# A change to a kernel

A Trainium2 kernel in Tile for eight cores. Each change is traced through the code before it is run; then its result is given, and at the end why.

## The inputs

From the reference program:

~~~python
D_MODEL = 1024
BATCH = 1
SEQ = 2048
DEPTH = 1
CONV_WIDTH = D_MODEL
CONV_GROUPS = 8
CONV_KERNEL = 31
SGU_WIDTH = D_MODEL
SGU_HEADS = 8
SGU_HEAD_DIM = SGU_WIDTH // SGU_HEADS
CHUNK = 128
EPS = 1e-6
OFF_A_VAL = 0
OFF_A_GLU = OFF_A_VAL + CONV_WIDTH
OFF_A_SILU = OFF_A_GLU + CONV_WIDTH
OFF_B_U = OFF_A_SILU + CONV_WIDTH
OFF_B_V = OFF_B_U + SGU_WIDTH
OFF_B_SILU = OFF_B_V + SGU_WIDTH
OFF_G_A = OFF_B_SILU + SGU_WIDTH
OFF_G_B = OFF_G_A + D_MODEL
IN_COLS = OFF_G_B + D_MODEL
kernel_name = "hybrid_conformer_conv_gmlp_adaln"
_first_inputs = setup_float32
_narrow_inputs = setup_float32
~~~

The reference program's inputs, by name, type and shape, before any split over the cores:

~~~text
x: bfloat16 [1, 2048, 1024]
c: bfloat16 [1, 1024]
w_ada: bfloat16 [1, 1024, 3072]
b_ada: bfloat16 [1, 3072]
g_pre: bfloat16 [1, 1024]
w_in: bfloat16 [1, 1024, 8192]
conv_w: bfloat16 [1, 31, 1024]
conv_b: bfloat16 [1, 1024]
conv_ln_g: bfloat16 [1, 1024]
conv_ln_b: bfloat16 [1, 1024]
w_conv_out: bfloat16 [1, 1024, 1024]
sgu_ln_g: bfloat16 [1, 1024]
sgu_ln_b: bfloat16 [1, 1024]
w_sgu: bfloat16 [1, 8, 128, 128]
b_sgu: bfloat16 [1, 8, 128]
w_sgu_out: bfloat16 [1, 1024, 1024]
w_o: bfloat16 [1, 1024, 1024]
g_final: bfloat16 [1024]
~~~

## The kernel

This version passes the check below.

~~~python
import concourse.bass as bass
from concourse import mybir
from concourse.libnrt import PhysicalAddress, get_dma_mask_from_physical, logical_to_physical_core_id
from concourse.masks import make_identity
AF = mybir.ActivationFunctionType
ALU = mybir.AluOpType
BF = mybir.dt.bfloat16
F32 = mybir.dt.float32
I32 = mybir.dt.int32
P = 128
KO = 8
T = 256
H = 32
NT = T + H
AW = 290
RW = 284
EPS = 1e-6
GROUPS = [list(range(8))]
def input_shard_spec():
    c = ("core_a", "core_b", "hbm")
    return {"w_ada": (None, None, c), "b_ada": (None, c)}
def kernel(tc, ins, outs):
    nc = tc.nc
    out = outs[0][0]
    pid = nc.sync.partition_id()
    pidv = nc.vector.partition_id()
    SYNC = mybir.DependencyInfo(mybir.DependencyClass.Sync, mybir.DependencyReason.DATA)
    def rsqrt(pool, v, name):
        shp = list(v.shape)
        yi = pool.tile(shp, I32, name=name + "_y")
        t = pool.tile(shp, F32, name=name + "_t")
        nc.vector.tensor_scalar(yi[:], v[:].bitcast(I32), 1, None, ALU.logical_shift_right)
        nc.vector.tensor_scalar(yi[:], yi[:], -1.0, float(0x5F3759DF), ALU.mult, ALU.add)
        yf = yi[:].bitcast(F32)
        for it in range(3):
            nc.vector.tensor_mul(t[:], yf, yf)
            nc.vector.scalar_tensor_tensor(out=t[:], in0=t[:], scalar=-0.5, in1=v[:], op0=ALU.mult, op1=ALU.mult)
            o = v[:] if it == 2 else yf
            nc.vector.scalar_tensor_tensor(out=o, in0=t[:], scalar=1.5, in1=yf, op0=ALU.add, op1=ALU.mult)
    with (
        tc.sbuf_pool(name="const", bufs=1) as cp,
        tc.sbuf_pool(name="work", bufs=1) as wk,
        tc.sbuf_pool(name="w", bufs=12) as wp,
        tc.tile_pool(name="dr", bufs=1, space=bass.MemoryType.DRAM) as dp,
        tc.psum_pool(name="mm", bufs=6) as pp,
        tc.psum_pool(name="sm", bufs=2) as sp,
        tc.manual_schedule(engines={mybir.EngineType.PE}),
    ):
        def after(d, other, reason="order"):
            tc.add_manual_dep(d.ins, other.ins.name, SYNC, reason=reason)
            return d
        c8 = cp.tile([KO, P], BF, name="c8")
        nc.scalar.dma_start(out=c8[:], in_=ins["c"].rearrange("a (ko p) -> (a ko) p", p=P))
        wada = cp.tile([P, KO, 384], BF, name="wada")
        wav = ins["w_ada"][0].rearrange("(ko p) n -> p ko n", p=P)
        for ks in (slice(0, 3), slice(3, 8)):
            nc.sync.dma_start(out=wada[:, ks, :], in_=wav[:, ks, :])
        x = ins["x"][0]
        xh = cp.tile([H, 1024], BF, name="xh")
        xo = cp.tile([P, 2, 1024], BF, name="xo")
        for t in range(2):
            nc.sync.dma_start(out=xo[:, t, :], in_=x[bass.ds(pid * T + t * P, P), :])
        nc.sync.dma_start(out=xh[:], in_=x[bass.ds(((pid + 7) & 7) * T + (T - H), H), :])
        bada = cp.tile([1, 384], BF, name="bada")
        nc.scalar.dma_start(out=bada[:], in_=ins["b_ada"][:, :])
        GPRE, CB, CLG, CLB = range(4)
        rows = cp.tile([32, P], BF, name="rows")
        def load_row(eng, i, nm):
            eng.dma_start(out=rows[8 * i:8 * i + 8, :], in_=ins[nm].rearrange("a (ko p) -> (a ko) p", p=P))
        load_row(nc.scalar, GPRE, "g_pre")
        w_in = ins["w_in"][0].rearrange("(ko p) n -> p ko n", p=P)
        def load_w(src, c0, dep=None):
            t = wp.tile([P, KO, 256], BF, name="wchunk")
            d = nc.sync.dma_start(out=t[:], in_=src[:, :, c0:c0 + 256])
            if dep is not None:
                after(d, dep, "gather of mod first")
            return t
        with tc.manual_schedule(engines={mybir.EngineType.DVE, mybir.EngineType.Activation}):
            warm = cp.tile([P, 512], BF, name="warm")
            nc.vector.memset(warm[:], 0.0)
            epst = cp.tile([P, 1], F32, name="epst")
            nc.vector.memset(epst[:], EPS)
            tl = cp.tile([P, 1], F32, name="tl")
            nc.scalar.activation(tl[:], epst[:], AF.Sqrt)
            ident = cp.tile([P, P], BF, name="ident")
            make_identity(nc, ident[:])
            ms = cp.tile([P, 3], F32, name="ms")
            nc.vector.memset(ms[:], 1.0)
            onec = cp.tile([P, P], BF, name="onec")
            nc.vector.memset(onec[:], 1.0)
            mtab = cp.tile([P, 8], F32, name="mtab")
            nc.vector.memset(mtab[:], 1.0)
            nc.vector.memset(mtab[:, 0:1], 0.0)
            maskh = cp.tile([P, 1], F32, name="maskh")
            nc.vector.tensor_copy(maskh[:], mtab[:, bass.ds(pidv, 1)])
            identf = cp.tile([8, 8], F32, name="identf")
            nc.vector.tensor_copy(identf[:], ident[0:8, 0:8])
            tri = cp.tile([P, P], BF, name="tri")
            nc.gpsimd.affine_select(out=tri[:], in_=onec[:], compare_op=ALU.is_ge, fill=0.0, base=0,
                                    pattern=[[1, P]], channel_multiplier=-1)
            for i, nm in ((CB, "conv_b"), (CLG, "conv_ln_g"), (CLB, "conv_ln_b")):
                load_row(nc.gpsimd, i, nm)
            cw = wk.tile([P, 1024], BF, name="cw")
            nc.gpsimd.memset(cw[:], 0.0)
            for j in range(4):
                n = 8 if j < 3 else 7
                nc.gpsimd.dma_start(out=cw[32 * j:32 * j + n, :], in_=ins["conv_w"][0][j::4, :])
            wps = sp.tile([P, 512], F32, name="wps", tag="small")
            def keep_warm(n):
                for _ in range(n):
                    nc.tensor.matmul(wps[:], lhsT=warm[:, 0:P], rhs=warm[:], start=True, stop=True)
            keep_warm(6)
            cps_ = sp.tile([P, KO], BF, name="cps_", tag="small")
            nc.tensor.transpose(cps_[:], c8[:], ident[0:8, 0:8])
            cT = cp.tile([P, KO], BF, name="cT")
            nc.vector.tensor_copy(cT[:], cps_[:])
            mps = sp.tile([1, 384], F32, name="mps", tag="small")
            for ko in range(KO):
                nc.tensor.matmul(mps[:], lhsT=cT[:, ko:ko + 1], rhs=wada[:, ko, :],
                                 start=(ko == 0), stop=(ko == KO - 1))
            mrow = cp.tile([1, 384], F32, name="mrow")
            madd = nc.vector.tensor_add(mrow[:], mps[:], bada[:])
            gpp = sp.tile([P, KO], BF, name="gpp", tag="small")
            nc.tensor.transpose(gpp[:], rows[0:8, :], ident[0:8, 0:8])
            wps = sp.tile([P, 512], F32, name="wps", tag="small")
            keep_warm(10)
            j0 = wk.tile([P, 1024], BF, name="j0", tag="T8")
            nc.scalar.activation(j0[:], xo[:, 0, :], AF.Square, accum_out=ms[:, 0:1])
            j1 = wk.tile([P, 1024], BF, name="j1", tag="T3")
            nc.vector.scalar_tensor_tensor(out=j1[:], in0=xo[:, 1, :], scalar=1.0, in1=xo[:, 1, :],
                                           op0=ALU.mult, op1=ALU.mult, accum_out=ms[:, 1:2])
            gpre = cp.tile([P, KO], F32, name="gpre")
            nc.vector.tensor_copy(gpre[:], gpp[:])
            jh = wk.tile([H, 1024], BF, name="jh", tag="T9")
            nc.scalar.activation(jh[:], xh[:], AF.Square, accum_out=ms[0:H, 2:3])
            std = cp.tile([P, 3], F32, name="std")
            nc.scalar.activation(std[:], ms[:], AF.Sqrt, bias=epst[:], scale=1.0 / 1024.0)
            rstd = cp.tile([P, 3], F32, name="rstd")
            nc.vector.reciprocal(rstd[:], std[:])
            xn = wk.tile([P, 2, 1024], BF, name="xn", tag="T1")
            xhn = wk.tile([H, 1024], BF, name="xhn", tag="T4")
            for q in range(2):
                qs = slice(512 * q, 512 * q + 512)
                nc.vector.tensor_scalar(xn[:, 0, qs], xo[:, 0, qs], rstd[:, 0:1], None, ALU.mult)
                nc.scalar.activation(xn[:, 1, qs], xo[:, 1, qs], AF.Identity, scale=rstd[:, 1:2])
                nc.vector.tensor_scalar(xhn[:, qs], xh[:, qs], rstd[0:H, 2:3], None, ALU.mult)
            mall = cp.tile([8, 384], F32, name="mall")
            tp = [pp.tile([P, 3, NT], BF, name=f"tp{q}", tag="mm") for q in range(3)]
            tps = [tp[ko // 3][:, ko % 3, :] for ko in range(KO)]
            def x_transposes(kos):
                for ko in kos:
                    ks = slice(ko * P, (ko + 1) * P)
                    for t in range(2):
                        nc.tensor.transpose(tps[ko][:, H + t * P:H + (t + 1) * P], xn[:, t, ks], ident[:])
            x_transposes(range(KO))
            for ko in range(KO):
                nc.tensor.transpose(tps[ko][:, 0:H], xhn[:, ko * P:(ko + 1) * P], ident[0:H, 0:H])
        with tc.collective(replica_groups=GROUPS, shared_outs=[mall[:]], sems=1) as cc:
            (recv,) = cc.sems
            inc = cc.remote_dma_broadcast_einops(mall[:], mrow[:], remote_sem=recv, repeat="R p f -> S (R p) f")
            cc.wait_inc(recv, inc, acquire=[mall[:]])
        modp = sp.tile([P, 24], F32, name="modp", tag="small")
        for m in range(3):
            nc.tensor.transpose(modp[:, m::3], mall[:, m * P:(m + 1) * P], identf[:])
        keep_warm(1)
        shift = cp.tile([P, KO], F32, name="shift")
        nc.scalar.copy(shift[:], modp[:, 0:8])
        sc = cp.tile([P, KO], F32, name="sc")
        nc.vector.scalar_tensor_tensor(out=sc[:], in0=modp[:, 8:16], scalar=1.0, in1=gpre[:],
                                       op0=ALU.add, op1=ALU.mult)
        hT = cp.tile([P, KO, NT], BF, name="hT")
        for ko in range(KO):
            if ko not in (1, 3, 6):
                hlast = nc.vector.tensor_scalar(hT[:, ko, :], tps[ko], sc[:, ko:ko + 1], shift[:, ko:ko + 1],
                                                ALU.mult, ALU.add)
            else:
                nc.scalar.activation(hT[:, ko, :], tps[ko], AF.Identity, bias=shift[:, ko:ko + 1],
                                     scale=sc[:, ko:ko + 1])
        tg = cp.tile([P, 1], F32, name="tg")
        nc.scalar.activation(tg[:], hT[:, 6, 0:1], AF.Gelu)
        WT = wk.tile([P, 32, 32], BF, name="WT")
        after(nc.vector.transpose(WT[:].rearrange("p b m -> p (b m)"), cw[:]), hlast)
        E = cp.tile([P, 32], BF, name="E")
        after(nc.vector.tensor_add(E[:], ident[:, 0:32], ident[:, 32:64]), hlast)
        nc.vector.tensor_add(E[:], E[:], ident[:, 64:96])
        nc.vector.tensor_add(E[:], E[:], ident[:, 96:128])
        pair = {}
        for n in (64, 32):
            pair[n] = cp.tile([P, P], F32, name=f"pair{n}")
            for j in range(P // n):
                if n == 64:
                    after(nc.vector.tensor_add(pair[n][:, 64 * j:64 * j + 64], ident[:, 0:64], ident[:, 64:128]), hlast)
                else:
                    nc.vector.tensor_copy(pair[n][:, 32 * j:32 * j + 32], E[:])
        nc.vector.tensor_scalar(E[:], E[:], 0.5, None, ALU.mult)
        Rt = []
        tanhs = []
        for hf in range(2):
            a = wk.tile([P, 4, AW], BF, name="a", bufs=2)
            nc.gpsimd.memset(a[:, :, NT:AW], 0.0)
            for q in range(2):
                wg = load_w(w_in, 1024 + 512 * hf + 256 * q, madd if hf or q else None)
                wv = load_w(w_in, 512 * hf + 256 * q, madd)
                pss = [pp.tile([P, NT], F32, name=f"gv{k}", tag="mm") for k in range(4)]
                order = [(k, ko) for k in range(4) for ko in range(KO)]
                if not (hf or q):
                    order.sort(key=lambda o: (o[0] == 3, o[1], o[0]))
                for k, ko in order:
                    i, w = k // 2, (wg, wv)[k % 2]
                    nc.tensor.matmul(pss[k][:], lhsT=w[:, ko, i * P:(i + 1) * P], rhs=hT[:, ko, :],
                                     start=(ko == 0), stop=(ko == KO - 1))
                for i in range(2):
                    g = 2 * q + i
                    gp, vp = pss[2 * i:2 * i + 2]
                    th = wk.tile([P, NT], F32, name="th", bufs=2)
                    tanhs.append(nc.scalar.activation(th[:], gp[:], AF.Tanh, scale=0.5))
                    nc.vector.scalar_tensor_tensor(out=a[:, g, 0:NT], in0=th[:], scalar=1.0, in1=vp[:],
                                                   op0=ALU.add, op1=ALU.mult)
            nc.vector.tensor_scalar(a[:, :, 0:H], a[:, :, 0:H], maskh[:], None, ALU.mult)
            ad = dp.tile([512, AW], BF, name=f"ad{hf}")
            nc.gpsimd.dma_start(out=ad[:].rearrange("(g c) u -> c g u", c=P), in_=a[:])
            R = wk.tile([P, 16, RW], BF, name=f"R{hf}", tag=f"E{1 + hf}")
            for j in range(4):
                nc.gpsimd.dma_start(out=R[32 * j:32 * j + 32, :, :],
                                    in_=ad[:].rearrange("(b c) u -> c b u", c=32)[:, :, 2 + j:2 + j + RW])
            Rt.append(R)
        wsg = wk.tile([P, 8, P], BF, name="wsg")
        after(nc.gpsimd.dma_start(out=wsg[:], in_=ins["w_sgu"][0].rearrange("h t s -> t h s")), tanhs[1])
        bsr = wk.tile([1, 8, P], BF, name="bsr")
        after(nc.gpsimd.dma_start(out=bsr[:], in_=ins["b_sgu"][:, :, :]), tanhs[1])
        slg = wk.tile([P, 1024], BF, name="slg")
        slb = wk.tile([P, 1024], BF, name="slb")
        after(nc.gpsimd.dma_start(out=slg[:], in_=ins["sgu_ln_g"][0, :].partition_broadcast(P)), tanhs[1])
        after(nc.gpsimd.dma_start(out=slb[:], in_=ins["sgu_ln_b"][0, :].partition_broadcast(P)), tanhs[1])
        gfin = {}
        for n in (64, 32):
            gfin[n] = cp.tile([P, 8 * n], BF, name=f"gfin{n}")
            for j in range(P // n):
                after(nc.gpsimd.dma_start(out=gfin[n][n * j:n * j + n, :],
                                          in_=ins["g_final"][8 * n * j:8 * n * j + 8 * n].partition_broadcast(n)),
                      tanhs[7])
        vps = sp.tile([P, 32], BF, name="vps", tag="small")
        nc.tensor.transpose(vps[:], rows[:], ident[0:32, 0:32])
        vec = cp.tile([P, 4, KO], F32, name="vec")
        nc.vector.tensor_copy(vec[:].rearrange("p v k -> p (v k)"), vps[:])
        gv = wk.tile([P, 2, 1024], BF, name="gv", tag="T9")
        st = wk.tile([P, 2, 2, 6], F32, name="st")
        for hf in range(2):
            wv = [load_w(w_in, 4096 + 512 * hf + 256 * q) for q in range(2)]
            for t in range(2):
                vp = pp.tile([P, 512], F32, name="vp2", tag="mm")
                for q in range(2):
                    for ko in range(KO):
                        nc.tensor.matmul(vp[:, 256 * q:256 * q + 256], lhsT=hT[:, ko, H + t * P:H + (t + 1) * P],
                                         rhs=wv[q][:, ko, :], start=(ko == 0), stop=(ko == KO - 1))
                nc.scalar.activation(gv[:, t, 512 * hf:512 * (hf + 1)], vp[:], AF.Gelu)
                nc.vector.bn_stats(st[:, t, hf, :], gv[:, t, 512 * hf:512 * (hf + 1)])
        wsT = wk.tile([P, 8, P], BF, name="wsT")
        for hh in range(2):
            tp = sp.tile([P, 4, P], BF, name="wtp", tag="small")
            for i in range(4):
                nc.tensor.transpose(tp[:, i, :], wsg[:, hh * 4 + i, :], ident[:])
            nc.vector.tensor_mul(wsT[:, hh * 4:hh * 4 + 4, :], tp[:], tri[:].unsqueeze(1).broadcast_to([P, 4, P]))
        mv = wk.tile([P, 2, 2], F32, name="mv")
        vn = wk.tile([P, 2, 1024], BF, name="vn", tag="T7")
        for t in range(2):
            nc.vector.bn_aggr(mv[:, t, :], st[:, t, :, :].rearrange("p a b -> p (a b)"))
        rv = wk.tile([P, 2], F32, name="rv")
        nc.vector.tensor_scalar(rv[:], mv[:, :, 1], EPS, None, ALU.add)
        rsqrt(wk, rv, "rv")
        for t in range(2):
            nc.vector.tensor_scalar(vn[:, t, :], gv[:, t, :], mv[:, t, 0:1], rv[:, t:t + 1],
                                    ALU.subtract, ALU.mult)
            nc.vector.tensor_mul(vn[:, t, :], vn[:, t, :], slg[:])
            nc.vector.tensor_add(vn[:, t, :], vn[:, t, :], slb[:])
        def proj(c0, func, dst, scale=1.0, part=range(4)):
            for q in part:
                w = load_w(w_in, c0 + 256 * q)
                ps = pp.tile([P, 2, T], F32, name="ps", tag="mm")
                for i in range(2):
                    cs = slice(i * P, (i + 1) * P)
                    for ko in range(KO):
                        nc.tensor.matmul(ps[:, i, :], lhsT=w[:, ko, cs], rhs=hT[:, ko, H:NT],
                                         start=(ko == 0), stop=(ko == KO - 1))
                act = nc.scalar.activation(dst[:, 2 * q:2 * q + 2, :], ps[:], func, scale=scale)
            return act
        gu = wk.tile([P, KO, T], BF, name="gu", tag="T3")
        proj(3072, AF.Gelu, gu)
        mallb = cp.tile([8, 384], BF, name="mallb")
        nc.vector.tensor_copy(mallb[:], mall[:])
        gate = cp.tile([P, 1024], BF, name="gate")
        for hf in range(2):
            gp = pp.tile([P, 512], F32, name="gtp", tag="mm")
            for R_, c0, n, o in (((5, 128, 256, 0), (6, 0, 256, 256)), ((6, 256, 128, 0), (7, 0, 384, 128)))[hf]:
                nc.tensor.matmul(gp[:, o:o + n], lhsT=ident[0:8, R_:R_ + 1].broadcast_to([8, P]),
                                 rhs=mallb[:, c0:c0 + n], start=True, stop=True)
            nc.vector.tensor_scalar(gate[:, 512 * hf:512 * hf + 512], gp[:], 0.5, None, ALU.mult)
        sz = wk.tile([P, KO, T], BF, name="sz", tag="T4")
        proj(5120, AF.Silu, sz, part=(0, 1))
        sg = wk.tile([P, KO, T], BF, name="sg", tag="T5")
        YB = wk.tile([P, KO, T], BF, name="YB")
        for h in range(8):
            s_ps = pp.tile([P, 2, P], F32, name="sps", tag="mm")
            for t in range(2):
                nc.tensor.matmul(s_ps[:, t, :], lhsT=vn[:, t, h * P:(h + 1) * P], rhs=wsT[:, h, :],
                                 start=True, stop=False)
                nc.tensor.matmul(s_ps[:, t, :], lhsT=onec[0:1, :], rhs=bsr[0:1, h, :], start=False, stop=True)
            nc.vector.tensor_mul(sg[:, h, :], s_ps[:].rearrange("p a b -> p (a b)"), gu[:, h, :])
        proj(5120, AF.Silu, sz, part=(2, 3))
        for q in range(4):
            nc.vector.tensor_mul(YB[:, 2 * q:2 * q + 2, :], sg[:, 2 * q:2 * q + 2, :], sz[:, 2 * q:2 * q + 2, :])
        Wd = wk.tile([P, 32, 8, 32], BF, name="Wd", tag="E0")
        for q in range(16):
            bs = slice(2 * q, 2 * q + 2)
            eng = nc.gpsimd if q % 8 < 3 else nc.vector
            eng.tensor_tensor(Wd[:, bs, :, :], WT[:, bs, 0:8].unsqueeze(3).broadcast_to([P, 2, 8, 32]),
                              E[:].unsqueeze(1).unsqueeze(1).broadcast_to([P, 2, 8, 32]), ALU.mult)
        y = wk.tile([P, KO, T], BF, name="y", tag="T1")
        ysq = wk.tile([P, KO, T], BF, name="ysq", tag="T8")
        ydone = []
        for g in range(KO):
            cps = pp.tile([P, T], F32, name="cps", tag="mm")
            R = Rt[g // 4]
            for m in range(8):
                for i in range(4):
                    nc.tensor.matmul(cps[32 * i:32 * i + 32, :], lhsT=Wd[:, 4 * g + i, m, :],
                                     rhs=R[:, (4 * g + i) % 16, 4 * m:4 * m + T],
                                     start=(m == 0), stop=(m == 7), tile_position=(0, 32 * i))
            ydone.append(nc.vector.tensor_scalar(y[:, g, :], cps[:], vec[:, CB, g:g + 1], None, ALU.add))
            nc.scalar.activation(ysq[:, g, :], cps[:], AF.Square, bias=vec[:, CB, g:g + 1])
        wo = wk.tile([P, KO, 1024], BF, name="wo")
        wov = ins["w_o"][0].rearrange("(ko p) n -> p ko n", p=P)
        for j in range(4):
            after(nc.gpsimd.dma_start(out=wo[:, :, 256 * j:256 * j + 256], in_=wov[:, :, 256 * j:256 * j + 256]),
                  ydone[2 * j])
        for j in range(4):
            cs = slice(256 * j, 256 * j + 256)
            nc.gpsimd.tensor_tensor(wo[:, :, cs], wo[:, :, cs], gate[:, cs].unsqueeze(1).broadcast_to([P, KO, 256]),
                                    ALU.mult)
        sza = wk.tile([P, KO, T], BF, name="sza", tag="T4")
        proj(2048, AF.Silu, sza)
        stp = sp.tile([P, 2, 2], F32, name="stp", tag="small")
        for t in range(2):
            for k, src in enumerate((y, ysq)):
                for g in range(KO):
                    nc.tensor.matmul(stp[:, t, k:k + 1], lhsT=src[:, g, t * P:(t + 1) * P], rhs=onec[:, 0:1],
                                     start=(g == 0), stop=(g == KO - 1))
        sts = wk.tile([P, 2, 2], F32, name="sts")
        nc.vector.tensor_scalar(sts[:], stp[:], 1.0 / 1024.0, None, ALU.mult)
        var = wk.tile([P, 2], F32, name="var")
        nc.vector.tensor_mul(var[:], sts[:, :, 0], sts[:, :, 0])
        nc.vector.tensor_sub(var[:], sts[:, :, 1], var[:])
        nc.vector.tensor_scalar(var[:], var[:], 0.0, EPS, ALU.max, ALU.add)
        rsqrt(wk, var, "var")
        dg = wk.tile([P, 2, 2, P], BF, name="dg")
        for t in range(2):
            nc.vector.tensor_scalar(dg[:, 0, t, :], ident[:], sts[:, t, 0:1], None, ALU.mult)
            nc.vector.tensor_scalar(dg[:, 1, t, :], ident[:], var[:, t:t + 1], None, ALU.mult)
        sB = wk.tile([P, KO, T], BF, name="sB", tag="T5")
        sA = wk.tile([P, KO, T], BF, name="sA", tag="T3")
        proj(7168, AF.Tanh, sB, 0.5, (0, 1))
        bps = sp.tile([P, 2, T], F32, name="bps", tag="small")
        for k in range(2):
            nc.tensor.matmul(bps[:, k, :], lhsT=onec[:], rhs=dg[:, k, :, :].rearrange("p t c -> p (t c)"),
                             start=True, stop=True)
        proj(7168, AF.Tanh, sB, 0.5, (2, 3))
        bst = wk.tile([P, 2, T], BF, name="bst")
        nc.vector.tensor_copy(bst[:], bps[:])
        YA = wk.tile([P, KO, T], BF, name="YA", tag="T7")
        yc = wk.tile([P, KO, T], BF, name="yc", tag="T8")
        yd = wk.tile([P, KO, T], BF, name="yd", tag="T9")
        for q in range(4):
            gs = slice(2 * q, 2 * q + 2)
            nc.vector.tensor_sub(yc[:, gs, :], y[:, gs, :], bst[:, 0:1, :].broadcast_to([P, 2, T]))
            nc.vector.tensor_mul(yc[:, gs, :], yc[:, gs, :], bst[:, 1:2, :].broadcast_to([P, 2, T]))
            for g in (2 * q, 2 * q + 1):
                nc.scalar.activation(yd[:, g, :], yc[:, g, :], AF.Silu, bias=vec[:, CLB, g:g + 1],
                                     scale=vec[:, CLG, g:g + 1])
            nc.vector.tensor_mul(YA[:, gs, :], yd[:, gs, :], sza[:, gs, :])
        ga = proj(6144, AF.Tanh, sA, 0.5)
        after(nc.scalar.activation(tl[:], sA[:, 7, 0:1], AF.Sqrt, scale=0.0, bias=epst[:]), ga)
        wcv = ins["w_conv_out"][0].rearrange("(ko p) n -> p ko n", p=P)
        wsv = ins["w_sgu_out"][0].rearrange("(ko p) n -> p ko n", p=P)
        wsl = [load_w(wsv, 256 * q) for q in range(4)]
        wcl = [load_w(wcv, 256 * q) for q in range(4)]
        waves = [(0, 64), (64, 64), (128, 64), (192, 32), (224, 32)]
        mBs, mTs, fps, sss = {}, {}, {}, {}
        def out_proj(w, wl, Y, halves):
            r0, n = waves[w]
            for hf in range(halves):
                m = KO // halves
                ps = pp.tile([P, m, n], F32, name="ops", tag="mm")
                for i in range(m):
                    o = hf * m + i
                    for ko in range(KO):
                        nc.tensor.matmul(ps[:, i, :], lhsT=wl[o // 2][:, ko, (o % 2) * P:(o % 2) * P + P],
                                         rhs=Y[:, ko, r0:r0 + n], start=(ko == 0), stop=(ko == KO - 1))
                yield hf * m, m, ps
        def stage_B(w):
            r0, n = waves[w]
            mB = wk.tile([P, KO, n], BF, name=f"mB{n}", bufs=2)
            for o, m, ps in out_proj(w, wsl, YB, 1):
                nc.vector.scalar_tensor_tensor(out=mB[:], in0=sB[:, :, r0:r0 + n],
                                               scalar=1.0, in1=ps[:], op0=ALU.add, op1=ALU.mult)
            mBs[w] = mB
        def stage_A(w):
            r0, n = waves[w]
            mT = wk.tile([P, KO, n], BF, name=f"mT{n}", bufs=2)
            for o, m, ps in out_proj(w, wcl, YA, 2):
                mA = wk.tile([P, m, n], BF, name=f"mA{n}", bufs=2)
                nc.vector.scalar_tensor_tensor(out=mA[:], in0=sA[:, o:o + m, r0:r0 + n],
                                               scalar=1.0, in1=ps[:], op0=ALU.add, op1=ALU.mult)
                nc.vector.tensor_add(mT[:, o:o + m, :], mA[:], mBs[w][:, o:o + m, :])
            mTs[w] = mT
        def stage_O(w):
            r0, n = waves[w]
            t, ro0 = divmod(r0, P)
            c = 8 * n
            ps = pp.tile([P, c], F32, name="fps", tag="mm")
            for k in range(KO + 1):
                ko = KO if k == 0 else k - 1
                for j in range(P // n):
                    cs = slice(c * j, c * j + c)
                    lt = ident[:, ro0:ro0 + n] if ko == KO else mTs[w][:, ko, :]
                    rh = xo[:, t, cs] if ko == KO else wo[:, ko, cs]
                    nc.tensor.matmul(ps[n * j:n * j + n, :], lhsT=lt, rhs=rh, start=(k == 0),
                                     stop=(k == KO), tile_position=(0, n * j))
            jk = wk.tile([P, c], BF, name=f"jk{n}")
            ss = wk.tile([P, 1], F32, name="ss", bufs=2)
            nc.scalar.activation(jk[:], ps[:], AF.Square, accum_out=ss[:])
            fps[w], sss[w] = ps, ss
        def stage_P(w):
            r0, n = waves[w]
            c, J = 8 * n, P // n
            ro = wk.tile([P, c], BF, name=f"ro{w}")
            sps = sp.tile([P, 1], F32, name="sps2", tag="small")
            nc.tensor.matmul(sps[:], lhsT=pair[n][:], rhs=sss[w][:], start=True, stop=True)
            sd = wk.tile([P, 1], F32, name="sd", bufs=2)
            nc.scalar.activation(sd[:], sps[:], AF.Sqrt, bias=epst[:], scale=1.0 / 1024.0)
            nc.vector.reciprocal(sd[:], sd[:])
            nc.vector.scalar_tensor_tensor(out=ro[:], in0=fps[w][:], scalar=sd[:], in1=gfin[n][:],
                                           op0=ALU.mult, op1=ALU.mult)
            o_view = out.rearrange("(s r) (j c) -> j r s c", s=8, j=J)[:, r0:r0 + n]
            every = wk.tile([P, 8, c], BF, name=f"every{w}", tag=f"E{w}")
            with tc.collective(replica_groups=GROUPS, shared_outs=[every[:]], sems=1, stream=f"wave{w}") as cc:
                (recv,) = cc.sems
                for arm in tc.SwitchCoreId([mybir.EngineType.Pool, mybir.EngineType.SP], n=256):
                    rank = arm.logical % 8
                    phys = [logical_to_physical_core_id(arm.logical - rank + r, arm.node_id_4, trn_type="TRN2")
                            for r in range(8)]
                    if rank:
                        to = PhysicalAddress.from_phys(phys[0], node_id=arm.node_id_4)
                        cc.remote_dma(every[:, rank, :], ro[:], remote_sem=recv, pid=to.pnc,
                                      routing_id=to.rid,
                                      dma_engine_mask=get_dma_mask_from_physical(phys[rank], phys[0]))
                    else:
                        k = sum(bin(get_dma_mask_from_physical(phys[r], phys[0])).count("1") for r in range(1, 8))
                        for j in range(J):
                            nc.sync.dma_start(out=o_view[j, :, 0, :], in_=ro[n * j:n * j + n, :])
                        cc.wait_entry_barrier(synchronizes=[every[:]])
                        cc.wait_inc(recv, k, acquire=[every[:]])
                        for j in range(J):
                            eng = nc.sync if j % 2 else nc.gpsimd
                            eng.dma_start(out=o_view[j, :, 1:8, :], in_=every[n * j:n * j + n, 1:8, :])
        stage_B(0)
        stage_A(0)
        for w in range(1, len(waves)):
            stage_B(w)
            stage_O(w - 1)
            stage_A(w)
            stage_P(w - 1)
        stage_O(len(waves) - 1)
        stage_P(len(waves) - 1)
~~~

## The check

Each version is built for the chip and then run in the instruction-level simulator with its race detector on. The run must end, and the outputs must be finite and agree with the reference within bounds. A version can fail by a data race, a semaphore race, a deadlock, NaN or inf, wrong values, a read of memory that it has not written, or a refusal by the build. The simulator fills memory that was never written with NaN and refuses most reads of bytes that still belong to an earlier tile. Tile gives a tile its slot at its first write; tiles of one tag take their slots in the order in which the code first writes them, while other ready work may be reordered; a deadlock over slots is found when the kernel is built.

## Change 1, to the kernel above

~~~diff
--- before.py
+++ after.py
@@ -56,11 +56,12 @@
         for ks in (slice(0, 3), slice(3, 8)):
             nc.sync.dma_start(out=wada[:, ks, :], in_=wav[:, ks, :])
         x = ins["x"][0]
-        xh = cp.tile([H, 1024], BF, name="xh")
+        xh = cp.tile([P, 256], BF, name="xh")
         xo = cp.tile([P, 2, 1024], BF, name="xo")
         for t in range(2):
             nc.sync.dma_start(out=xo[:, t, :], in_=x[bass.ds(pid * T + t * P, P), :])
-        nc.sync.dma_start(out=xh[:], in_=x[bass.ds(((pid + 7) & 7) * T + (T - H), H), :])
+        xhv = x[bass.ds(((pid + 7) & 7) * T + (T - H), H), :].rearrange("r (q c) -> q r c", q=4)
+        nc.sync.dma_start(out=xh[:], in_=xhv)
         bada = cp.tile([1, 384], BF, name="bada")
         nc.scalar.dma_start(out=bada[:], in_=ins["b_ada"][:, :])
         GPRE, CB, CLG, CLB = range(4)
@@ -84,7 +85,7 @@
             nc.scalar.activation(tl[:], epst[:], AF.Sqrt)
             ident = cp.tile([P, P], BF, name="ident")
             make_identity(nc, ident[:])
-            ms = cp.tile([P, 3], F32, name="ms")
+            ms = cp.tile([P, 4], F32, name="ms")
             nc.vector.memset(ms[:], 1.0)
             onec = cp.tile([P, P], BF, name="onec")
             nc.vector.memset(onec[:], 1.0)
@@ -98,6 +99,13 @@
             tri = cp.tile([P, P], BF, name="tri")
             nc.gpsimd.affine_select(out=tri[:], in_=onec[:], compare_op=ALU.is_ge, fill=0.0, base=0,
                                     pattern=[[1, P]], channel_multiplier=-1)
+            E = cp.tile([P, 32], BF, name="E")
+            nc.vector.tensor_add(E[:], ident[:, 0:32], ident[:, 32:64])
+            nc.vector.tensor_add(E[:], E[:], ident[:, 64:96])
+            nc.vector.tensor_add(E[:], E[:], ident[:, 96:128])
+            pair = {n: cp.tile([P, P], F32, name=f"pair{n}") for n in (64, 32)}
+            nc.vector.tensor_copy(pair[32][:].rearrange("p (j r) -> p j r", r=32),
+                                  E[:].unsqueeze(1).broadcast_to([P, 4, 32]))
             for i, nm in ((CB, "conv_b"), (CLG, "conv_ln_g"), (CLB, "conv_ln_b")):
                 load_row(nc.gpsimd, i, nm)
             cw = wk.tile([P, 1024], BF, name="cw")
@@ -105,7 +113,7 @@
             for j in range(4):
                 n = 8 if j < 3 else 7
                 nc.gpsimd.dma_start(out=cw[32 * j:32 * j + n, :], in_=ins["conv_w"][0][j::4, :])
-            wps = sp.tile([P, 512], F32, name="wps", tag="small")
+            wps = pp.tile([P, 512], F32, name="wps", tag="mm")
             def keep_warm(n):
                 for _ in range(n):
                     nc.tensor.matmul(wps[:], lhsT=warm[:, 0:P], rhs=warm[:], start=True, stop=True)
@@ -122,39 +130,49 @@
             madd = nc.vector.tensor_add(mrow[:], mps[:], bada[:])
             gpp = sp.tile([P, KO], BF, name="gpp", tag="small")
             nc.tensor.transpose(gpp[:], rows[0:8, :], ident[0:8, 0:8])
-            wps = sp.tile([P, 512], F32, name="wps", tag="small")
+            wps = pp.tile([P, 512], F32, name="wps", tag="mm")
             keep_warm(10)
             j0 = wk.tile([P, 1024], BF, name="j0", tag="T8")
             nc.scalar.activation(j0[:], xo[:, 0, :], AF.Square, accum_out=ms[:, 0:1])
+            CU = 704
             j1 = wk.tile([P, 1024], BF, name="j1", tag="T3")
-            nc.vector.scalar_tensor_tensor(out=j1[:], in0=xo[:, 1, :], scalar=1.0, in1=xo[:, 1, :],
+            nc.vector.scalar_tensor_tensor(out=j1[:, 0:CU], in0=xo[:, 1, 0:CU], scalar=1.0, in1=xo[:, 1, 0:CU],
                                            op0=ALU.mult, op1=ALU.mult, accum_out=ms[:, 1:2])
-            gpre = cp.tile([P, KO], F32, name="gpre")
-            nc.vector.tensor_copy(gpre[:], gpp[:])
-            jh = wk.tile([H, 1024], BF, name="jh", tag="T9")
-            nc.scalar.activation(jh[:], xh[:], AF.Square, accum_out=ms[0:H, 2:3])
+            jh = wk.tile([P, 256], BF, name="jh", tag="T9")
+            nc.scalar.activation(jh[:], xh[:], AF.Square, accum_out=ms[:, 3:4])
+            nc.scalar.activation(j1[:, CU:1024], xo[:, 1, CU:1024], AF.Square, accum_out=ms[:, 2:3])
+            hps = sp.tile([P, 1], F32, name="hps", tag="small")
+            nc.tensor.matmul(hps[:], lhsT=pair[32][:], rhs=ms[:, 3:4], start=True, stop=True)
+            nc.vector.tensor_add(ms[:, 1:2], ms[:, 1:2], ms[:, 2:3])
+            nc.vector.tensor_copy(ms[:, 2:3], hps[:])
             std = cp.tile([P, 3], F32, name="std")
-            nc.scalar.activation(std[:], ms[:], AF.Sqrt, bias=epst[:], scale=1.0 / 1024.0)
+            nc.scalar.activation(std[:], ms[:, 0:3], AF.Sqrt, bias=epst[:], scale=1.0 / 1024.0)
             rstd = cp.tile([P, 3], F32, name="rstd")
             nc.vector.reciprocal(rstd[:], std[:])
             xn = wk.tile([P, 2, 1024], BF, name="xn", tag="T1")
-            xhn = wk.tile([H, 1024], BF, name="xhn", tag="T4")
-            for q in range(2):
-                qs = slice(512 * q, 512 * q + 512)
-                nc.vector.tensor_scalar(xn[:, 0, qs], xo[:, 0, qs], rstd[:, 0:1], None, ALU.mult)
-                nc.scalar.activation(xn[:, 1, qs], xo[:, 1, qs], AF.Identity, scale=rstd[:, 1:2])
-                nc.vector.tensor_scalar(xhn[:, qs], xh[:, qs], rstd[0:H, 2:3], None, ALU.mult)
+            xhn = wk.tile([P, 256], BF, name="xhn", tag="T4")
+            gpre = cp.tile([P, KO], F32, name="gpre")
+            nc.scalar.activation(xn[:, 1, 512:1024], xo[:, 1, 512:1024], AF.Identity, scale=rstd[:, 1:2])
+            nc.vector.tensor_scalar(xn[:, 0, 0:512], xo[:, 0, 0:512], rstd[:, 0:1], None, ALU.mult)
+            nc.vector.tensor_scalar(xn[:, 1, 0:512], xo[:, 1, 0:512], rstd[:, 1:2], None, ALU.mult)
+            nc.vector.tensor_scalar(xhn[:], xh[:], rstd[:, 2:3], None, ALU.mult)
+            nc.vector.tensor_scalar(xn[:, 0, 512:1024], xo[:, 0, 512:1024], rstd[:, 0:1], None, ALU.mult)
+            nc.vector.tensor_copy(gpre[:], gpp[:])
             mall = cp.tile([8, 384], F32, name="mall")
             tp = [pp.tile([P, 3, NT], BF, name=f"tp{q}", tag="mm") for q in range(3)]
             tps = [tp[ko // 3][:, ko % 3, :] for ko in range(KO)]
             def x_transposes(kos):
                 for ko in kos:
-                    ks = slice(ko * P, (ko + 1) * P)
                     for t in range(2):
-                        nc.tensor.transpose(tps[ko][:, H + t * P:H + (t + 1) * P], xn[:, t, ks], ident[:])
-            x_transposes(range(KO))
+                        nc.tensor.transpose(tps[ko][:, H + t * P:H + (t + 1) * P], xn[:, t, ko * P:(ko + 1) * P],
+                                            ident[:])
+            x_transposes(range(4))
             for ko in range(KO):
-                nc.tensor.transpose(tps[ko][:, 0:H], xhn[:, ko * P:(ko + 1) * P], ident[0:H, 0:H])
+                q, b = divmod(ko, 2)
+                qs = slice(32 * q, 32 * q + 32)
+                nc.tensor.transpose(tps[ko][:, 0:H], xhn[qs, b * P:(b + 1) * P], ident[qs, qs],
+                                    tile_position=(32 * q, 0))
+            x_transposes(range(4, KO))
         with tc.collective(replica_groups=GROUPS, shared_outs=[mall[:]], sems=1) as cc:
             (recv,) = cc.sems
             inc = cc.remote_dma_broadcast_einops(mall[:], mrow[:], remote_sem=recv, repeat="R p f -> S (R p) f")
@@ -169,30 +187,21 @@
         nc.vector.scalar_tensor_tensor(out=sc[:], in0=modp[:, 8:16], scalar=1.0, in1=gpre[:],
                                        op0=ALU.add, op1=ALU.mult)
         hT = cp.tile([P, KO, NT], BF, name="hT")
-        for ko in range(KO):
-            if ko not in (1, 3, 6):
-                hlast = nc.vector.tensor_scalar(hT[:, ko, :], tps[ko], sc[:, ko:ko + 1], shift[:, ko:ko + 1],
-                                                ALU.mult, ALU.add)
-            else:
-                nc.scalar.activation(hT[:, ko, :], tps[ko], AF.Identity, bias=shift[:, ko:ko + 1],
-                                     scale=sc[:, ko:ko + 1])
+        with tc.manual_schedule(engines={mybir.EngineType.DVE, mybir.EngineType.Activation}):
+            for ko in range(KO):
+                if ko not in (1, 4, 6):
+                    hlast = nc.vector.tensor_scalar(hT[:, ko, :], tps[ko], sc[:, ko:ko + 1], shift[:, ko:ko + 1],
+                                                    ALU.mult, ALU.add)
+                else:
+                    nc.scalar.activation(hT[:, ko, :], tps[ko], AF.Identity, bias=shift[:, ko:ko + 1],
+                                         scale=sc[:, ko:ko + 1])
         tg = cp.tile([P, 1], F32, name="tg")
         nc.scalar.activation(tg[:], hT[:, 6, 0:1], AF.Gelu)
         WT = wk.tile([P, 32, 32], BF, name="WT")
         after(nc.vector.transpose(WT[:].rearrange("p b m -> p (b m)"), cw[:]), hlast)
-        E = cp.tile([P, 32], BF, name="E")
-        after(nc.vector.tensor_add(E[:], ident[:, 0:32], ident[:, 32:64]), hlast)
-        nc.vector.tensor_add(E[:], E[:], ident[:, 64:96])
-        nc.vector.tensor_add(E[:], E[:], ident[:, 96:128])
-        pair = {}
-        for n in (64, 32):
-            pair[n] = cp.tile([P, P], F32, name=f"pair{n}")
-            for j in range(P // n):
-                if n == 64:
-                    after(nc.vector.tensor_add(pair[n][:, 64 * j:64 * j + 64], ident[:, 0:64], ident[:, 64:128]), hlast)
-                else:
-                    nc.vector.tensor_copy(pair[n][:, 32 * j:32 * j + 32], E[:])
-        nc.vector.tensor_scalar(E[:], E[:], 0.5, None, ALU.mult)
+        after(nc.vector.tensor_scalar(E[:], E[:], 0.5, None, ALU.mult), hlast)
+        for j in range(2):
+            after(nc.vector.tensor_add(pair[64][:, 64 * j:64 * j + 64], ident[:, 0:64], ident[:, 64:128]), hlast)
         Rt = []
         tanhs = []
         for hf in range(2):
@@ -226,8 +235,9 @@
             Rt.append(R)
         wsg = wk.tile([P, 8, P], BF, name="wsg")
         after(nc.gpsimd.dma_start(out=wsg[:], in_=ins["w_sgu"][0].rearrange("h t s -> t h s")), tanhs[1])
-        bsr = wk.tile([1, 8, P], BF, name="bsr")
-        after(nc.gpsimd.dma_start(out=bsr[:], in_=ins["b_sgu"][:, :, :]), tanhs[1])
+        bsr = wk.tile([P, 8, P], BF, name="bsr")
+        after(nc.gpsimd.dma_start(out=bsr[:].rearrange("p h t -> p (h t)"),
+                                  in_=ins["b_sgu"][0].rearrange("h t -> (h t)").partition_broadcast(P)), tanhs[1])
         slg = wk.tile([P, 1024], BF, name="slg")
         slb = wk.tile([P, 1024], BF, name="slb")
         after(nc.gpsimd.dma_start(out=slg[:], in_=ins["sgu_ln_g"][0, :].partition_broadcast(P)), tanhs[1])
@@ -303,9 +313,10 @@
             s_ps = pp.tile([P, 2, P], F32, name="sps", tag="mm")
             for t in range(2):
                 nc.tensor.matmul(s_ps[:, t, :], lhsT=vn[:, t, h * P:(h + 1) * P], rhs=wsT[:, h, :],
-                                 start=True, stop=False)
-                nc.tensor.matmul(s_ps[:, t, :], lhsT=onec[0:1, :], rhs=bsr[0:1, h, :], start=False, stop=True)
-            nc.vector.tensor_mul(sg[:, h, :], s_ps[:].rearrange("p a b -> p (a b)"), gu[:, h, :])
+                                 start=True, stop=True)
+            nc.vector.tensor_add(sg[:, h, :].rearrange("p (a b) -> p a b", a=2), s_ps[:],
+                                 bsr[:, h:h + 1, :].broadcast_to([P, 2, P]))
+            nc.vector.tensor_mul(sg[:, h, :], sg[:, h, :], gu[:, h, :])
         proj(5120, AF.Silu, sz, part=(2, 3))
         for q in range(4):
             nc.vector.tensor_mul(YB[:, 2 * q:2 * q + 2, :], sg[:, 2 * q:2 * q + 2, :], sz[:, 2 * q:2 * q + 2, :])
@@ -383,10 +394,11 @@
         wsv = ins["w_sgu_out"][0].rearrange("(ko p) n -> p ko n", p=P)
         wsl = [load_w(wsv, 256 * q) for q in range(4)]
         wcl = [load_w(wcv, 256 * q) for q in range(4)]
+        groups = [(0, 64), (64, 64), (128, 64), (192, 64)]
         waves = [(0, 64), (64, 64), (128, 64), (192, 32), (224, 32)]
         mBs, mTs, fps, sss = {}, {}, {}, {}
         def out_proj(w, wl, Y, halves):
-            r0, n = waves[w]
+            r0, n = groups[w]
             for hf in range(halves):
                 m = KO // halves
                 ps = pp.tile([P, m, n], F32, name="ops", tag="mm")
@@ -397,14 +409,14 @@
                                          rhs=Y[:, ko, r0:r0 + n], start=(ko == 0), stop=(ko == KO - 1))
                 yield hf * m, m, ps
         def stage_B(w):
-            r0, n = waves[w]
+            r0, n = groups[w]
             mB = wk.tile([P, KO, n], BF, name=f"mB{n}", bufs=2)
             for o, m, ps in out_proj(w, wsl, YB, 1):
                 nc.vector.scalar_tensor_tensor(out=mB[:], in0=sB[:, :, r0:r0 + n],
                                                scalar=1.0, in1=ps[:], op0=ALU.add, op1=ALU.mult)
             mBs[w] = mB
         def stage_A(w):
-            r0, n = waves[w]
+            r0, n = groups[w]
             mT = wk.tile([P, KO, n], BF, name=f"mT{n}", bufs=2)
             for o, m, ps in out_proj(w, wcl, YA, 2):
                 mA = wk.tile([P, m, n], BF, name=f"mA{n}", bufs=2)
@@ -421,7 +433,7 @@
                 ko = KO if k == 0 else k - 1
                 for j in range(P // n):
                     cs = slice(c * j, c * j + c)
-                    lt = ident[:, ro0:ro0 + n] if ko == KO else mTs[w][:, ko, :]
+                    lt = ident[:, ro0:ro0 + n] if ko == KO else mTs[r0 // 64][:, ko, r0 % 64:r0 % 64 + n]
                     rh = xo[:, t, cs] if ko == KO else wo[:, ko, cs]
                     nc.tensor.matmul(ps[n * j:n * j + n, :], lhsT=lt, rhs=rh, start=(k == 0),
                                      stop=(k == KO), tile_position=(0, n * j))
@@ -464,10 +476,12 @@
                             eng.dma_start(out=o_view[j, :, 1:8, :], in_=every[n * j:n * j + n, 1:8, :])
         stage_B(0)
         stage_A(0)
-        for w in range(1, len(waves)):
+        for w in range(1, 4):
             stage_B(w)
             stage_O(w - 1)
             stage_A(w)
             stage_P(w - 1)
-        stage_O(len(waves) - 1)
-        stage_P(len(waves) - 1)
+        stage_O(3)
+        stage_O(4)
+        stage_P(3)
+        stage_P(4)
~~~

### Trace

1. The hunks, in order.
 - `xh` becomes [128, 256], partition 32q+r. Its DMA source is viewed as `"r (q c) -> q r c"`, q=4.
 - `ms` widens to 4 columns.
 - `E` and `pair[32]` move up into the manual DVE/Activation block.
 - Both `wps` tiles move from tag "small" (2 banks) to "mm" (6 banks).
 - The statistics change: `j1` is split at 704, `jh` is [128, 256], and a new `hps` takes tag "small".
 - The normalisation is reordered. `xhn` is [128, 256], and its transposes carry `tile_position=(32 * q, 0)` between two halves of `x_transposes`.
 - The `hT` loop becomes manual, with Activation taking 1, 4, 6. `E` is halved after `hlast`, and `pair[64]` is filled there.
 - `bsr` is broadcast to 128 partitions, and the bias matmul becomes a Vector add.
 - Stages B and A run on four `groups` of 64 rows. O and P keep five `waves`.

2. `xh` load. The destination is [128, 256] and the source is 4 x 32 x 256, the same 32768 elements. Walking q, r, c puts row r, columns 256q..256q+255, on partition 32q+r. The destination's partition step is one row. The ranks differ (2 against 3), and the printed lines do not show whether the builder compares shapes or element counts. No fault can be drawn from that alone.

3. Halo sum. `E[k, r]` is 1 where k%32 = r. `pair[32]` copies it four times, in fp32, before `E` is halved. `hps[m]` is therefore the sum over q of `ms[32q + m%32, 3]`, the full row sum on each of the four partitions. `ms[:, 3:4]` comes from `jh` on Activation. Is column 2 overwritten too early? It first holds the tail of `j1`; `tensor_add(ms[:, 1:2], ...)` reads it, then `tensor_copy(ms[:, 2:3], hps[:])` replaces it. DVE order is manual and Tile supplies the waits. `std` reads columns 0:3 afterwards. Values hold.

4. Tag "small", two banks: `cps_` A, `mps` B, `gpp` A after the `cT` copy, `hps` B after `madd`, `modp` B after the `hps` copy. The `gpre` copy is now last in the DVE block. It waits for nothing that needs `modp`, so no cycle forms.

5. Tag "mm", six banks: `wps` 0, `wps` 1, `tp0..2` in 2..4, `gv0` in 5. `gv1` takes the first `wps` bank; `gv2` takes the second after `keep_warm(1)`, which precedes it on PE. `gv3` takes `tp0` once `hT` 0, 1, 2 are done. Those reads wait on `modp`, which is earlier on PE. No slot deadlock.

6. Halo transposes. For ko=0, 1: q=0, partitions 0-31. For ko=2, 3: q=1, partitions 32-63. For ko=4, 5: q=2. For ko=6, 7: q=3. The input `xhn[qs, b*P:...]` is columns 256q+128b = 128ko, and `ident[qs, qs]` is a 32 x 32 identity at the same start partition. The tile position matches the operands. The values are right if the writes land.

7. Where do these writes land? `tp[ko // 3]` is [128, 3, 288] bf16 = 1728 bytes, within one bank. `tp[0]` holds ko 0, 1, 2; `tp[1]` holds 3, 4, 5; `tp[2]` holds 6, 7. In the loop, ko=1 (row tile 0) is followed at once by ko=2 (row tile 32), both writing all 128 partitions of the `tp[0]` bank. Next, ko=3 (row tile 32) and ko=4 (row tile 64) both write the `tp[1]` bank. For 5 to 6 the bank changes.

8. Does anything order 1 against 2? Both are PE instructions in program order, with disjoint columns; between two PE instructions Tile leaves queue order only. The Trainium skill's TensorE page says that matmuls in distinct row groups run concurrently, starting about 4 ns apart. Its PSUM page says that different row tiles may not access one bank at the same time, that software must synchronise them, and that two such writes to one bank x quadrant raise a collision at four or more fp32 columns. Each transpose here writes 32 bf16 columns, 16 fp32 words, into all four quadrants. Completion in program order does not close this, because the overlap itself is the conflict.

9. Could the older transposes hide it? `x_transposes(range(4))` uses all 128 rows and comes before ko=0; the second half comes after ko=7. Nothing stands between 1 and 2, or between 3 and 4. The earlier code read only `xhn` partitions 0:32 through `ident[0:H, 0:H]`, so all its halo transposes shared row group 0. The separation is lost with this change.

10. `hT` and `E`. `tg` still reads `hT[:, 6]`, which Activation writes. `E` is halved after its copy into `pair[32]` and before `Wd`. Both halves of `pair[64]` are written before stage P reads them.

11. SGU bias. `s_ps` is [channel, t, position], and `bsr[:, h:h+1, :]` broadcast over t gives b[h, position] on every partition, as the rank-one matmul did. The add has one PSUM input and one SBUF input, legal for Vector. `sg` is rounded to bf16 once more, a small error. `bsr` already reserved 2048 bytes per partition.

12. Groups. `mTs[r0 // 64]` for wave 3 (192) is group 3, offset 0; for wave 4 (224) it is group 3, offset 32. With `bufs=2`, mT 2 and 3 coexist; O(2) precedes A(3). At the end `fps` 3 and 4 use two of six banks, and `ss` 4 reuses the buffer of `ss` 2, read by P(2) earlier. `ident[:, 96:128]` matches ro0=96. This part closes.

13. Weighing. Arithmetic, slots and stages close. The open fault is the adjacent row-tile writes of ko=1/2 and 3/4 into one bank with nothing between them, present on every schedule because PE order is manual. The rank mismatch in the `xh` DMA stays a lesser doubt. Whether the simulator models PE row-tile overlap is not shown, which leaves a real chance of passing. The forecast is a PSUM bank conflict.

Verdict before the run: it fails with a data race (chance of passing: 36 in 100).

### Result

The version failed with a data race.

~~~text
concourse.bass_interp.WorkerRaceCondition: Worker process crashed during simulation: 1 (exit code 1), 2 (exit code 1), 3 (exit code 1), 4 (exit code 1), 5 (exit code 1), 6 (exit code 1), 7 (exit code 1), 8 (exit code 1)
Worker 1 raised bass_rust.PsumBankConflict: PSUM bank conflict (core 0): PE WRITE(tp0_233) and the earlier PE WRITE(tp0_233) both use PSUM bank 1, partitions 0-31, and nothing orders them: the earlier instruction is PE instruction #73 and engine PE is only synchronized with PE instructions through #53. PSUM collision: two Tensor Engine matmuls from different row tiles (stationary operands at SBUF partitions 0 and 32, tiling mode 32x128) write the same PSUM bank quadrant (partitions 0-127 and 0-127) without ordering. The PE array runs different row tiles of one tiling mode concurrently; on trn2 [cut]
Prior Instruction I-245 :  PE Matmult out=[dt.bfloat16@tp0_233_set+288:[[864, 128], [1, 32]]] in=[dt.bfloat16@ident_139_set:[[128, 32], [1, 32]], dt.bfloat16@xhn_224_set+128:[[256, 32], [1, 128]]] start_tensor_calc=True stop_tensor_calc=True is_transpose=True tile_size=(32, 128) tile_position=(0, 0) ldweights=False  layer=timed_kernel
Current Instruction I-246 :  PE Matmult out=[dt.bfloat16@tp0_233_set+576:[[864, 128], [1, 32]]] in=[dt.bfloat16@ident_139_set+4128:[[128, 32], [1, 32]], dt.bfloat16@xhn_224_set+8192:[[256, 32], [1, 128]]] start_tensor_calc=True stop_tensor_calc=True is_transpose=True tile_size=(32, 128) tile_position=(32, 0) ldweights=False  layer=timed_kernel
Prior Instruction Traceback:
File "kernel.py", line 173, in kernel
nc.tensor.transpose(tps[ko][:, 0:H], xhn[qs, b * P:(b + 1) * P], ident[qs, qs],
~~~

## Trying a fix

Steps 7 and 8 found this. I-245 is ko=1, PE #73, row tile 0; I-246 is ko=2, row tile 32. Both write `tp0_233`, PSUM bank 1. Grouping by `ko // 2` gives each row tile its own bank, mending 3/4 too.

~~~diff
--- before.py
+++ after.py
@@ -160,6 +160,6 @@
             nc.vector.tensor_copy(gpre[:], gpp[:])
             mall = cp.tile([8, 384], F32, name="mall")
-            tp = [pp.tile([P, 3, NT], BF, name=f"tp{q}", tag="mm") for q in range(3)]
-            tps = [tp[ko // 3][:, ko % 3, :] for ko in range(KO)]
+            tp = [pp.tile([P, 2, NT], BF, name=f"tp{q}", tag="mm") for q in range(4)]
+            tps = [tp[ko // 2][:, ko % 2, :] for ko in range(KO)]
             def x_transposes(kos):
                 for ko in kos:
~~~

Row tile 32q now writes only `tp[q]`, 1152 bytes in one bank. Two `wps` and four `tp` tiles fill the six "mm" banks. `gv0` and `gv1` follow the `wps` tiles; `gv2` and `gv3` wait for `hT` 0 to 3, which need only the earlier `modp`, so no cycle forms. Full-row transposes after the halo ones in `tp2` and `tp3` use another tiling mode, a small risk. Faults in the stages not yet simulated remain the larger doubt. Chance of passing: 83 in 100.

The patched version passed the check.

The pass confirms that separate banks close the reported conflict; the patched version was not run on a chip. The patch cures the fault: pairs 1/2, 3/4 and 5/6 each change bank, and nothing is added to order them, so the row tiles may still overlap. It gives up one spare "mm" bank: `gv2` now waits for the release of `tp[0]`, where it could take a `wps` bank before.

## Why change 1 failed

The rule that decides the case stands on the Trainium skill's PSUM page: different row tiles may not write one PSUM bank at the same time, and software must keep them apart. Before the change every halo transpose read partitions 0:32, so all shared one row tile.

A chip would be harmed too: the skill reports error 1004 for such writes at four or more fp32 columns, and each transpose here covers 16 words (this kernel not run on a chip).

The trace in hindsight. The forecast was right, and by the real cause; steps 7 and 8 decided it. Recounted: 3 x 288 x 2 = 1728 bytes per tile in the failing version, and 2 x 288 x 2 = 1152 in the patched version.

The first result settles step 13's doubt about whether the simulator models row-tile overlap, and step 2's doubt about the `xh` shapes: the kernel was built and ran past that load. The pass of the patched version bears out the later parts of the change, steps 10 to 12 among them, which the failing run had not reached. For step 5, the patched version needs a new count, two `wps` and four `tp` tiles in six banks, and it also builds without a deadlock over slots.

To carry over. When a change splits PE matmuls or transposes over several row tiles, list which PSUM bank and quadrants each one writes. Compare every two from different row tiles of one tiling mode that nothing orders, not only neighbours in the queue; disjoint columns and PE queue order do not separate two such row tiles in one bank quadrant.
